# A change to a kernel

A Trainium2 kernel in Tile. Each change is traced through the code before it is run; then its result is given, and at the end why.

## The inputs

From the reference program:

~~~python
D_MODEL = 1024
BATCH = 1
SEQ = 256
DEPTH = 1
N_MEM = 256
HEAD_DIM = 64
FOX_HEADS = D_MODEL // HEAD_DIM
FOX_W = FOX_HEADS * HEAD_DIM
SB_HEADS = D_MODEL // HEAD_DIM
SB_W = SB_HEADS * HEAD_DIM
LRU_W = D_MODEL
LRU_BLOCKS = D_MODEL // HEAD_DIM
LRU_BW = LRU_W // LRU_BLOCKS
LRU_CONV = 4
LRU_C = 8.0
MEM_HEADS = 4
MEM_HD = D_MODEL // MEM_HEADS
MEM_W = MEM_HEADS * MEM_HD
N_BRANCH = 4
BRANCH_W = D_MODEL
D_FF = ((8 * D_MODEL // 3 + 255) // 256) * 256
FFN_CONV = 3
Q_BLOCK = 128
EPS = 1e-6
N_IN = 3 * FOX_W + FOX_HEADS + 2 * LRU_W + 3 * SB_W + MEM_W + N_BRANCH * D_MODEL
DEPTH_2 = 2
GRID_W = 64
CTX_LEN = 256
N_HEADS = 8
N_KV_HEADS = 2
HEAD_DIM_2 = 128
Q_PER_KV = N_HEADS // N_KV_HEADS
ROPE_THETA = 10000.0
GLA_HEADS = 4
GLA_DK = D_MODEL // 2 // GLA_HEADS
GLA_DV = D_MODEL // GLA_HEADS
GLA_RANK = 16
GLA_TAU = 16.0
GLA_CHUNK = 64
CONV_CH = D_MODEL
CONV_WIDTH = 31
D_FF_2 = -(-8 * D_MODEL // (3 * 256)) * 256
ALPHA = (2.0 * DEPTH_2) ** 0.25
def setup_inputs(seed=0):
    out = dict(first_inputs(seed))
    for name, value in second_inputs(seed + 1).items():
        if name != "x":
            out[name + "_2"] = value
    return out
def setup_inputs(seed=0):
    import zlib
    import numpy as np
    out = dict(_drawn_inputs(seed))
    spreads = {}
    factors = {'attn_norm_g': 6.676,
     'mem_norm_g': 8.0,
     'fox_q_norm_g': 8.0,
     'fox_k_norm_g': 8.0,
     'lru_conv_b': 5.65,
     'lru_b_a': 8.0,
     'lru_b_x': 8.0,
     'mem_q_norm_g': 8.0,
     'mem_k_norm_g': 8.0,
     'b_gate': 8.0,
     'ffn_norm_g': 4.93,
     'ffn_conv_b': 8.0,
     'ctx_2': 8.0,
     'c_ctx_2': 8.0,
     'b_ada_2': 6.706,
     'q_norm_2': 8.0,
     'k_norm_2': 8.0,
     'w_att_o_2': 7.4,
     'gla_w_a2_2': 8.0,
     'gla_b_a_2': 8.0,
     'gla_norm_2': 8.0,
     'conv_b_dw_2': 8.0,
     'conv_ln_g_2': 8.0,
     'conv_ln_b_2': 8.0}
    for name, (base, spread) in spreads.items():
        noise = np.random.default_rng([zlib.crc32(name.encode()), seed]).standard_normal(out[name].shape)
        drawn = base * np.exp(spread * noise) if base else spread * noise
        out[name] = jnp.asarray(drawn.astype(out[name].dtype))
    for name, factor in factors.items():
        out[name] = (out[name] * factor).astype(out[name].dtype)
    return out
~~~

## The kernel

This version passes the check below. Parts that the changes do not touch are left out, as marked.

~~~python
import math
from contextlib import ExitStack, contextmanager
from itertools import chain
import numpy as np
import concourse.bass as bass
import concourse.tile as tile
from concourse import mybir
F32 = mybir.dt.float32
F32R = mybir.dt.float32r
I32 = mybir.dt.int32
U8 = mybir.dt.uint8
AF = mybir.ActivationFunctionType
ALU = mybir.AluOpType
AX = mybir.AxisListType
P = 128
D = 1024
T = 256
KT = 8
FT = 22
EPS = 1e-6
ALPHA = 4.0 ** 0.25
# ... lines 22 to 24 left out
for _n, _w in (("foxq", D), ("foxk", D), ("foxv", D), ("foxf", 16), ("lrux", D), ("lrug", D),
               ("sbq", D), ("sbk", D), ("sbv", D), ("memq", D), ("gates", 4 * D)):
    C1[_n] = (_o, _o + _w)
    _o += _w
C2 = {}
_o = 0
for _n, _w in (("k", 256), ("v", 256), ("kg", 512), ("vg", D), ("glr", 32), ("q", D), ("qg", 512),
# ... lines 32 to 39 stand in the diff
         ("foxq", "F", 8), ("foxk", "F", 8), ("foxv", "V", 8),
         ("sbq", "F", 8), ("sbk", "F", 8), ("sbv", "V", 8), ("memq", "F", 8)]
    p += [(f"gb{n}", "F", 16) for n in range(4)]
    p += [("out", "F", 8), ("gu", "F", 2 * FT), ("dn", "D", 24)]
    for l in range(2):
# ... lines 45 to 51 stand in the diff
        o += n
    return pos, o
POS, NUNITS = _plan()
PV = {}
_o = 0
for _n, _w in (("attn_g", 8), ("mem_g", 8), ("bf", 1), ("fqg", 2), ("fkg", 2), ("lcw", 32), ("lcb", 8), ("lba", 8),
               ("lbx", 8), ("lam", 8), ("mqg", 2), ("mkg", 2), ("bgate", 32), ("ffn_g", 8), ("fcw", 66), ("fcb", 22),
               *[(f"{n}{l}", w) for l in range(2) for n, w in (
                   ("qn", 1), ("kn", 1), ("gn", 2), ("dw", 248), ("dwb", 8), ("clg", 8), ("clb", 8),
                   ("l1g", 8), ("l1b", 8), ("l2g", 8), ("l2b", 8), ("bada", 48))],
               ("c", 16)):
    PV[_n] = (_o, _o + _w)
    _o += _w
# ... lines 65 to 71 stand in the diff
CB = {}
_o = 0
for _n, _w in (("b64", P), ("nT", P), ("nones", P), ("cmask", T), ("smask", P), ("samask", P)):
    CB[_n] = (_o, _o + _w)
    _o += _w
NCB = _o
def _consts():
    c = np.zeros((P, NCC), np.float32)
    c1 = np.zeros((P, NCB), np.float32)
    i = np.arange(P)
    def put(n, v):
        d, t = (c, CC) if n in CC else (c1, CB)
        d[:, t[n][0]:t[n][1]] = v
    put("ident", np.eye(P))
# ... lines 86 to 92 stand in the diff
    put("smask", (i[:, None] < i[None]).astype(np.float32))
    put("samask", np.where(i[:, None] < i[None], 0.0, -BIG))
    t = np.arange(T)
    inv = 10000.0 ** (-np.arange(0, 64, 2, dtype=np.float32) / np.float32(64))
    inv = inv.astype(np.float32)
    ang = np.concatenate([(t // 64).astype(np.float32)[:, None] * inv, (t % 64).astype(np.float32)[:, None] * inv], -1)
    co, si = np.cos(ang).T, np.sin(ang).T
    put("cosx", np.concatenate([co, co], 0))
    put("sinx", np.concatenate([-si, si], 0))
    g = np.zeros((P, len(LEVELS), P), np.float32)
    for n, s in enumerate(LEVELS):
# ... lines 104 to 108 left out
def _pack(x):
    ws = np.zeros((NUNITS, P, 1024), np.float32)
    def f(m):
        return m.reshape(KT, P, m.shape[1] // P, P).transpose(2, 1, 0, 3)
    def putf(name, m):
        u = f(m)
        ws[POS[name]:POS[name] + len(u)] = u.reshape(len(u), P, 1024)
    def putpair(name, a, b):
        u = np.stack([f(a), f(b)], 1)
        u = u.reshape(-1, P, 1024)
        ws[POS[name]:POS[name] + len(u)] = u
    def putv(name, m):
# ... lines 121 to 137 stand in the diff
    putv("memv", wk[:, D:])
    for n in ("lrux", "lrug", "foxq", "foxk", "sbq", "sbk", "memq"):
        putf(n, w[:, slice(*C1[n])])
    for n in ("foxv", "sbv"):
        putv(n, w[:, slice(*C1[n])])
    g = w[:, slice(*C1["gates"])]
    for n in range(4):
        putpair(f"gb{n}", g[:, n * D:(n + 1) * D], x["w_branch"][0, n])
# ... lines 146 to 152 stand in the diff
        def col(n):
            return w[:, slice(*C2[n])]
        def per_head(m):
            return m.reshape(D, -1, P)[:, :, order].reshape(D, -1)
# ... lines 157 to 161 left out
        putv(f"vg{l}", col("vg"))
        gl = np.zeros((D, P), np.float32)
# ... lines 164 to 166 left out
        glu = col("glu")
        putpair(f"glu{l}", glu[:, D:], glu[:, :D])
        ga = col("gates")
        for n, o in enumerate(("w_att_o_2", "w_gla_o_2", "w_conv_o_2")):
# ... lines 171 to 177 stand in the diff
        v = v.reshape(-1, P).T
        a, b = PV[n]
        pv[:, a:a + v.shape[1]] = v
    vec("attn_g", x["attn_norm_g"][0])
    vec("mem_g", x["mem_norm_g"][0])
    pv[:16, PV["bf"][0]] = x["b_forget"][0]
    for n, k in (("fqg", "fox_q_norm_g"), ("fkg", "fox_k_norm_g")):
        pv[:64, PV[n][0]] = x[k][0]
        pv[64:, PV[n][0] + 1] = x[k][0]
# ... lines 187 to 210 left out
    cc = np.stack([x["c_2"][0].reshape(KT, P), x["c_ctx_2"].reshape(KT, P)], -1)
    pv[:, PV["c"][0]:PV["c"][1]] = cc.transpose(1, 0, 2).reshape(P, 16)
    wl = np.zeros((P, 2, KT, P), np.float32)
# ... lines 214 to 217 left out
    wff = x["w_in"][0][:, slice(*C1["foxf"])].reshape(KT, P, 16).transpose(1, 0, 2)
# ... lines 219 to 225 left out
    tok = np.stack([fm(x["x"][0]), fm(x["mem"][0]), fm(x["ctx_2"][0])])
# ... lines 227 to 231 left out
def run(*gens):
    for g in gens:
        for _ in g:
            pass
def step(g, n):
    for _ in range(n):
        if next(g, g) is g:
            return False
    return True
def weave(*parts):
    live = list(parts)
    while live:
        live = [(g, n) for g, n in live if step(g, n)]
# ... lines 245 to 255 left out
class Builder:
    AHEAD = 2
    def __init__(self, tc, a, ctx, order=None):
        self.tc, self.nc, self.a, self.ctx = tc, tc.nc, a, ctx
        self.n_lo = 0
        self.lo_pool = (3, 5)
        self.order, self.asked, self.ready = order, [], []
        self.n_ready = 0
# ... lines 264 to 269 stand in the diff
        self.stp = ep(name="stp", bufs=1, space=bass.MemoryType.PSUM)
    def act(self, out, in_, f=AF.Copy, **k):
        return self.nc.scalar.activation(out, in_, f, **k)
    def tt(self, out, a, b, op, eng=None):
        return (eng or self.nc.vector).tensor_tensor(out=out, in0=a, in1=b, op=op)
    def stt(self, out, a, s, b, op0, op1):
        return self.nc.vector.scalar_tensor_tensor(out=out, in0=a, scalar=s, in1=b, op0=op0, op1=op1)
# ... lines 277 to 279 left out
    def mm(self, out, l, r, start=True, stop=True, **k):
# ... lines 281 to 290 left out
    def cst(self, n):
        if n in CC:
            return self.cc[:, slice(*CC[n])]
        return self.cb[:, slice(*CB[n])]
    @contextmanager
    def pool(self, name, side=None):
        kw = {} if side is None else {"side": side}
        with self.tc.tile_pool(name=name, bufs=1, reuse_waits="tile", **kw) as p:
            yield p
    @contextmanager
    def phase(self, name, t1=6, t2=6, t4=0):
        old = getattr(self, "tmp", None)
        with self.pool(name) as p:
            self.tmp = (p, {"t1": t1, "t2": t2, "t4": t4})
            yield p
        self.tmp = old
    def t(self, name, w=T, rows=P):
        p, bufs = self.tmp
        tag = "t1" if w <= T else "t2" if w <= 512 else "t4"
        return p.tile([rows, w], F32, tag=tag, name=name, bufs=bufs[tag])
# ... lines 311 to 316 left out
    def split(self, src, hi, lo, eng=None):
        self.act(hi, src)
        self.tt(lo, src, hi.bitcast(F32), ALU.subtract, eng or self.lo_eng())
# ... lines 320 to 322 left out
    def unit(self, idx, n=1024):
        if self.order is None:
            self.asked.append((idx, n))
            return Null(), Null()
        assert self.order[len(self.asked)] == (idx, n)
        self.asked.append((idx, n))
        while self.n_ready < min(len(self.asked) + self.AHEAD, len(self.order)):
            self.ready.append(self.load(*self.order[self.n_ready]))
            self.n_ready += 1
        return self.ready.pop(0)
    def load(self, idx, n):
        raw = self.wp.tile([P, 1024], F32, tag="raw", name="raw", bufs=3)
# ... lines 335 to 340 left out
    def mm3(self, o, w, x, nk, xk, first=True, last=True):
        hi, lo = w
        xh, xl = x
        c = lambda t, k: t[:, k * P:(k + 1) * P]
        for k in range(nk):
            self.mm(o, c(hi, k), xh(xk + k), start=first and k == 0, stop=False)
        for k in range(nk):
            self.mm(o, c(hi, k), xl(xk + k), start=False, stop=False)
        for k in range(nk):
            self.mm(o, c(lo, k), xh(xk + k), start=False, stop=last and k == nk - 1)
    def pair(self, name, i, h, n=2):
        hh, hl = h
        ps = self.mmp.tile([P, 512], F32, tag="mm", name="mm")
# ... lines 354 to 357 left out
    def proj_pair(self, name, ft, ha, hb, N):
        out = []
        ps = None
        for j, (hh, hl) in enumerate((ha, hb)):
            if N == 512 or j == 0:
                ps = self.mmp.tile([P, 512], F32, tag="mm", name="mm")
            o = ps[:, :N] if N == 512 else ps[:, j * N:(j + 1) * N]
            w = self.unit(POS[name] + 2 * ft + j)
            self.mm3(o, w, (lambda k, hh=hh: hh[:, k], lambda k, hl=hl: hl[:, k]), KT, 0)
            out.append(o)
        return out
    def tok(self, name, c, h):
        hh, hl = h
        w = [self.unit(POS[name] + 2 * c + j) for j in range(2)]
        ps = self.mmp.tile([P, 512], F32, tag="mm", name="mm")
        for t in range(2):
            n = 0
            for x, part in ((hh, 0), (hl, 0), (hh, 1)):
                for k in range(KT):
                    wk = w[k // 4][part][:, (k % 4) * T:(k % 4 + 1) * T]
                    self.mm(ps[:, t * T:(t + 1) * T], x[:, k, t * P:(t + 1) * P], wk, start=n == 0, stop=n == 23)
                    n += 1
        return ps.rearrange("p (t c) -> p t c", t=2)
    def rsqrt(self, ps, w, n):
        v, r, t = self.t("nv", w), self.t("nr", w), self.t("nt", w)
        self.ts(v, ps, 1.0 / n, EPS, ALU.mult, ALU.add)
        self.ts(r.bitcast(I32), v.bitcast(I32), -0.5, float(0x5F377000), ALU.mult, ALU.add)
        for c in (1.5009, 1.5000006):
            self.tt(t, r, r, ALU.mult)
            self.stt(t, t, -0.5, v, ALU.mult, ALU.mult)
# ... lines 388 to 394 stand in the diff
        ps = self.st()[:, :T]
        self.mm(ps, self.ones(), s)
        return ps
    def total_sq(self, x):
        ps = self.st()[:, :T]
        for f in range(0, KT, 4):
# ... lines 401 to 403 left out
            self.tt(a, a, b, ALU.add)
            for j in range(2):
                self.mm(ps, self.ones(), a[:, j * T:(j + 1) * T], start=f + j == 0, stop=f + j == 5)
        return ps
    def rms_h(self, x, g, hh, hl):
        r = self.rsqrt(self.total_sq(x), T, D)
        for f in range(KT):
            t = self.t("ht")
            self.stt(t, x[:, f], self.pvc(g, f), r, ALU.mult, ALU.mult)
            self.split(t, hh[:, f], hl[:, f])
# ... lines 414 to 417 left out
    def modulate(self, x, xc, sc, sh, hh, hl):
        r = self.ln_core(x, xc)
        for f in range(KT):
            t = self.t("ht")
            self.stt(t, xc[:, f], sc[:, f:f + 1], r, ALU.mult, ALU.mult)
            self.act(hh[:, f], t, AF.Identity, bias=sh[:, f:f + 1])
            self.stt(hl[:, f], t, sh[:, f:f + 1], hh[:, f].bitcast(F32), ALU.add, ALU.subtract)
    def post(self, z, g, b):
        r = self.ln_core(z, z)
        for f in range(KT):
            t = self.t("ht")
            self.stt(t, z[:, f], self.pvc(g, f), r, ALU.mult, ALU.mult)
            self.act(z[:, f], t, AF.Identity, bias=self.pvc(b, f))
    def attend(self, q, segs, vt, nd, evac):
        nk = len(segs) * T
        nkt = nk // P
        prs = []
        for qt in range(2):
# ... lines 436 to 442 left out
            self.act(pr[:, :nk], ps[:, :nk], AF.Exp, bias=nm, accum_out=sm)
            self.nc.vector.reciprocal(rs, sm)
            self.ts(pr[:, :nk], pr[:, :nk], rs, None, ALU.mult)
            prs.append(pr)
        pts = []
        for i in range(0, nkt, 2):
            ps = self.ps("pt")
            for kt in range(i, i + 2):
                for qt in range(2):
                    o = (kt - i) * T + qt * P
                    self.nc.tensor.transpose(ps[:, o:o + P], prs[qt][:, kt * P:(kt + 1) * P], self.cst("ident"))
            pt = self.t("ptsb", 512)
            (self.act if i == 0 else self.nc.vector.tensor_copy)(pt, ps)
            pts.append(pt)
        ov = self.ps("av")
        for d in range(nd):
            for kt in range(nkt):
# ... lines 460 to 498 stand in the diff
            weave((fox, 2), (self.branch(1, h, yl, acc, False), 1))
            ys = newy()
            stick = self.stick(h, ys, bp)
            step(stick, 3)
            bf = self.branch(0, h, yf, acc, False)
            weave((stick, 3), (bf, 1))
            run(bf)
            run(self.branch(2, h, ys, acc, False))
            mx = newy()
# ... lines 508 to 518 stand in the diff
                self.act(gp[:, 2:], pg)
                c = self.t("cv")
                w = lambda i: self.pvc("fcw", i * FT + ft)
                self.ts(c, gp[:, 0:T], w(0), self.pvc("fcb", ft), ALU.mult, ALU.add)
                self.stt(c, gp[:, 1:1 + T], w(1), c, ALU.mult, ALU.add)
# ... lines 524 to 530 stand in the diff
        for f in range(KT):
            self.act(mx[0][:, f], acc[:, f], scale=0.5)
            self.stt(mx[1][:, f], acc[:, f], 0.5, mx[0][:, f].bitcast(F32), ALU.mult, ALU.subtract)
    def gated(self, name, ft, h, y, acc, first, bias):
        pg, py = self.proj_pair(name, ft, h, y, T)
        t = self.t("gt")
        self.act(t, pg, AF.Tanh, bias=bias, scale=0.5)
        if first:
            self.stt(acc[:, ft], t, 1.0, py, ALU.add, ALU.mult)
        else:
            self.stt(t, t, 1.0, py, ALU.add, ALU.mult)
            self.tt(acc[:, ft], acc[:, ft], t, ALU.add, self.nc.gpsimd)
    def branch(self, n, h, y, acc, first):
        for ft in range(KT):
            self.gated(f"gb{n}", ft, h, y, acc, first, self.hbg[:, n * 8 + ft:n * 8 + ft + 1])
            yield
    def mem_kv(self, mh, mk, mv):
        for f in range(0, KT, 2):
            self.mem_norm(self.pair("memk", f, mh), mk[:, f:f + 2], self.pvs("mkg"))
            yield
            self.act(mv[:, :, f * P:f * P + T], self.tok("memv", f // 2, mh))
            yield
    def mem(self, h, mk, mv, y):
        for f in range(0, KT, 2):
            mq = self.t("mq", 512).rearrange("p (f n) -> p f n", n=T)
            self.mem_norm(self.pair("memq", f, h), mq, self.mqg)
            self.attend([mq[:, 0], mq[:, 1]], [[mk[:, f], mk[:, f + 1]]],
                        lambda kt, d: mv[:, kt, (f + d) * P:(f + d + 1) * P], 2,
                        lambda ov: [self.psplit(ov[:, d * T:(d + 1) * T], y[0][:, f + d], y[1][:, f + d])
                                    for d in range(2)])
            yield
    def mem_norm(self, ps, out, g):
        raw, sq = self.t("hraw", 512), self.t("hsq", 512)
# ... lines 564 to 571 left out
    def lru(self, h, y, bp):
        nc = self.nc
        for f in range(0, KT, 2):
            ps = self.pair("lrux", f, h)
            xc = bp.tile([P, 2, T], F32, tag="xc", name="xc", bufs=2)
# ... lines 577 to 598 left out
    def lru_tile(self, f, xc, ga, y):
        nc = self.nc
        ps = self.ps("lr")
# ... lines 602 to 608 left out
        self.act(av, nl, AF.Exp, scale=-1.0)
# ... lines 610 to 613 left out
        self.tt(ix, ix, th, ALU.mult)
        nc.vector.tensor_tensor_scan(out=th, data0=av, data1=ix, initial=0.0, op0=ALU.mult, op1=ALU.add)
        self.stt(th, th, 0.25, ga, ALU.mult, ALU.mult)
        self.split(th, y[0][:, f], y[1][:, f])
    def fox(self, h, y, bp):
        nc = self.nc
        ps = self.st()
        wf = self.wff
        n = 0
        for x, w in ((h[0], wf[0]), (h[1], wf[0]), (h[0], wf[1])):
            for k in range(KT):
                self.mm(ps[:16, :T], w[:, k * 16:(k + 1) * 16], x[:, k], start=n == 0, stop=n == 23)
                n += 1
        z, e = self.t("fz", rows=16), self.t("fe", rows=16)
        ncf = bp.tile([16, T], F32, tag="ncf", name="ncf")
        self.act(z, ps[:16, :T], AF.Identity, bias=self.pvc("bf")[:16])
# ... lines 630 to 636 stand in the diff
        def norm(ps, tag, g):
            raw, sq = self.t("hraw", 512), self.t("hsq", 512)
            self.act(raw, ps)
            self.act(sq, ps, AF.Square)
            st = self.st()
            self.mm(st, self.cst("b64"), sq)
            r = self.rsqrt(st, 512, 64)
            out = [bp.tile([P, 2, T], F32, tag=f"{tag}{i}", name=f"{tag}{i}", bufs=2) for i in range(2)]
            for i in range(2):
                self.stt(flat(out[i]), raw, g[:, i:i + 1], r, ALU.mult, ALU.mult)
            return out
        spare = (64, 0)
        for f in range(0, KT, 2):
            qz = norm(self.pair("foxq", f, h), "qz", self.fqg)
            for i, row in enumerate(spare):
                nc.gpsimd.memset(qz[i][row:row + 1], 1.0)
            yield
# ... lines 654 to 682 left out
                nc.tensor.transpose(pt[:, o:o + P], s[:, c:c + P], self.cst("ident"))
# ... lines 684 to 688 left out
        self.act(out, out, AF.Exp, scale=-1.0)
# ... lines 690 to 701 left out
    def stick(self, h, y, bp):
        nc = self.nc
        for f in range(0, KT, 2):
# ... lines 705 to 714 left out
            for j in range(2):
                pts = [self.stick_head(qz[half][:, j], k[:, j]) for half in range(2)]
                self.av_pair(y, f + j, v, j, pts)
                yield
    def stick_head(self, q, k):
# ... lines 720 to 722 left out
        self.mm(z[:, :T], k[:, :P], q)
        self.mm(z[:, T:384], k[:, P:], q[:, P:], start=False, skip_group_check=True)
        e = self.t("se", 384)
        self.softplus_abs(e, z[:, :384])
        self.stt(e, z[:, :384], 0.0, e, ALU.max, ALU.add)
        self.tt(dg(e), dg(e), self.cst("smask").unsqueeze(1).to_broadcast([P, 2, P]), ALU.mult, nc.gpsimd)
        kw = dict(start=False, stop=True, skip_group_check=True)
        self.mm(z[:, :T], self.cst("nT"), e[:, :T], **kw)
        self.mm(z[:, P:T], self.cst("nones"), e[:, T:384], **kw)
        self.mm(z[:, T:384], self.cst("nT"), e[:, T:384], **kw)
        w = self.t("sw", 384)
        self.tt(dg(w), dg(z[:, :384]), self.cst("samask").unsqueeze(1).to_broadcast([P, 2, P]), ALU.add)
# ... lines 735 to 778 stand in the diff
                if k < KT - 1:
                    yield
            s = self.cp.tile([P, T], F32, tag="adas", name="adas")
            self.act(s, ps[:, :T])
            pt = ps[:, T:]
            for b in range(2):
                nc.tensor.transpose(pt[:, b * P:(b + 1) * P], s[:, b * P:(b + 1) * P], self.cst("ident"))
            for v in range(2):
                src = pt.rearrange("p (b j c) -> p j b c", b=2, j=4)[:, :, :, v]
                o = PV[f"bada{l}"][0] + g * 8
                self.tt(out[v][:, g * 8:(g + 1) * 8].rearrange("p (j b) -> p j b", b=2), src,
                        self.pv[:, o:o + 8].rearrange("p (j b) -> p j b", b=2), ALU.add)
# ... lines 791 to 793 left out
            yield
    def qk_norm(self, ps, out, g):
        raw, sq = self.t("hraw", 512), self.t("hsq", 512)
# ... lines 797 to 809 left out
    def gla_in(self, l, h, bp, with_q):
# ... lines 811 to 813 left out
        vg = [None, None]
# ... lines 815 to 822 left out
        def pair(hp):
# ... lines 824 to 829 left out
            vg[hp] = bp.tile([P, 2, 512], F32, tag="vg", name="vg", bufs=2)
# ... lines 831 to 834 left out
    def kv_in(self, l, h, bp, tag=""):
# ... lines 836 to 838 left out
        self.act(vt, self.tok(f"v{l}", 0, h))
        return kt, vt
    def gates_cum(self, glr, hp):
        nc = self.nc
        cum = self.t("cum", 1024).rearrange("p (d h n) -> p d h n", d=2, h=2)
        for d in range(2):
            ps = self.ps("gz")
            for i in range(2):
                hd = 2 * hp + i
                self.mm(ps[:, i * T:(i + 1) * T], self.w2[:, d, hd * P:(hd + 1) * P], glr)
            e = self.t("ge", 512)
            self.softplus_abs(e, ps)
            self.stt(e, ps, 0.0, e, ALU.min, ALU.subtract)
            for i in range(2):
# ... lines 853 to 859 stand in the diff
        nc = self.nc
        cum = self.gates_cum(glr, hp)
        yield
        if new_S is not None:
            self.gla_state(hp, qk, vg, cum, new_S)
            yield
        qkp = qk[:, 2 * hp:2 * hp + 2]
# ... lines 867 to 869 left out
        for li, sz in enumerate(LEVELS):
            nb = T // (2 * sz)
            F = self.t("gF", 1024).rearrange("p (h w n) -> p h w n", h=2, w=2)
            for i in range(2):
                v = lambda t: t.rearrange("p (b two s) -> p b two s", two=2, s=sz)
                B, C, FQ, FK = v(cum[:, 0, i]), v(cum[:, 1, i]), v(F[:, i, 0]), v(F[:, i, 1])
# ... lines 876 to 896 left out
        ps = self.ps("ga").rearrange("p (h b n) -> p h b n", h=2, n=P)
# ... lines 898 to 933 left out
    def gla_state(self, hp, qk, vg, cum, S):
# ... lines 935 to 938 left out
        self.act(w, w, AF.Exp, scale=1.0 / 16.0)
        for d in range(2):
            self.tt(w[:, d], w[:, d], qk[:, 2 * hp:2 * hp + 2, 1], ALU.mult)
        for i in range(2):
            hd = 2 * hp + i
            pt = self.ps("gt")
            for d in range(2):
                for jt in range(2):
                    c = (2 * d + jt) * P
                    nc.tensor.transpose(pt[:, c:c + P], w[:, d, i, jt * P:(jt + 1) * P], self.cst("ident"))
            kt = self.t("gkt", 512)
            self.act(kt, pt)
            ps = self.ps("gs").rearrange("p (d n) -> p d n", d=2)
            for d in range(2):
                for jt in range(2):
                    c = (2 * d + jt) * P
# ... lines 955 to 965 stand in the diff
                     for c in "hl")
    def ctx_memory(self, l, h, bp, keep):
        qk, vg, glr, gates, pairs = self.gla_in(l, h, bp, False)
        S = keep.tile([P, 2, 4, T], F32, tag="ct", name="S")
        run(gates, pairs[0])
        cum = self.gates_cum(glr, 0)
        self.gla_state(0, qk, vg, cum, S)
        run(pairs[1])
        cum = self.gates_cum(glr, 1)
        self.gla_state(1, qk, vg, cum, S)
        kt, vt = self.kv_in(l, h, keep)
        return kt, vt, S
    def attention(self, l, h, y, kt, vt, mem, bp):
        nd = 1
        for f in range(0, KT, 2):
            q = bp.tile([P, 2, T], F32, tag="q", name="q", bufs=2)
# ... lines 982 to 993 left out
        for ft, yp in enumerate(yps):
# ... lines 995 to 1002 left out
    def glu(self, l, h, yps):
        nc = self.nc
        for ft, yp in enumerate(yps):
            pg, pa = self.proj_pair(f"glu{l}", ft, h, h, T)
            t = self.t("gt")
            self.act(t, pg, AF.Tanh, scale=0.5)
            nc.gpsimd.memset(yp[:, :15], 0.0)
            nc.gpsimd.memset(yp[:, 15 + T:], 0.0)
            self.stt(yp[:, 15:15 + T], t, 1.0, pa, ALU.add, ALU.mult)
            yield
    def mix(self, l, h, x, ada, mem, bp, keep, then=None):
        nc = self.nc
        self.act(x, x, scale=ALPHA)
        qk, vg, glr, gates, pairs = self.gla_in(l, h, bp, True)
        S = mem[2] if mem else None
        new_S = None if mem else keep.tile([P, 2, 4, T], F32, tag="S", name="S")
        gla = [self.gla_pair(l, hp, qk, vg, glr, S, new_S) for hp in range(2)]
        run(gates)
        kt, vt = self.kv_in(l, h, bp if mem else keep, "x" if mem else "")
        if mem:
            self.rope(kt)
# ... lines 1024 to 1031 stand in the diff
                yield
        att = self.attention(l, h, ya, kt, vt, mem, bp)
        conv = self.conv(l, yps, ca)
        side = chain(pairs[0], self.glu(l, h, yps), pairs[1])
        step(att, 1)
        for i in range(16):
            step(att, 1)
            step(side, 1)
            if i >= 4:
                step(gla[0], 1)
# ... lines 1042 to 1047 stand in the diff
            step(g0, 1)
            step(conv, 2)
        run(gla[1], g0)
        yg = newy()
        for f in range(0, KT, 2):
# ... lines 1053 to 1055 left out
            for j in range(2):
                sj = s[:, j * T:(j + 1) * T]
                self.tt(sj, sj, qk[:, f // 2, j], ALU.mult, nc.gpsimd)
                self.split(sj, yg[0][:, f + j], yg[1][:, f + j])
            step(conv, 2)
        g1 = gated(1, yg)
        step(g1, 3)
        run(conv)
        yc = newy()
        r = self.ln_core(ca, ca)
        for f in range(KT):
            t = self.t("ht")
            self.stt(t, ca[:, f], self.pvc(f"clg{l}", f), r, ALU.mult, ALU.mult)
            self.act(t, t, AF.Silu, bias=self.pvc(f"clb{l}", f))
            self.split(t, yc[0][:, f], yc[1][:, f])
        run(g1, gated(2, yc))
# ... lines 1072 to 1074 left out
        self.halve(acc, mx)
        for f in range(0, KT, 2):
            ps = self.pair(f"out{l}", f, mx)
            for j in range(2):
                self.stt(x[:, f + j], ps[:, j * T:(j + 1) * T], ada[:, 16 + f + j:17 + f + j], x[:, f + j],
# ... lines 1080 to 1119 stand in the diff
            self.ts(t, self.pvs(n), 0.5, None, ALU.mult)
        self.spl, e = c("spl", 8), c("spe", 8)
        self.softplus_abs(e, self.pvs("lam"))
        self.ts(self.spl, self.pvs("lam"), 0.0, None, ALU.min)
        self.tt(self.spl, e, self.spl, ALU.subtract)
        self.ts(self.spl, self.spl, 4.0, None, ALU.mult)
        self.fqg = c("fqgs", 2)
        self.ts(self.fqg, self.pvs("fqg"), 0.125, None, ALU.mult)
        self.mqg = c("mqgs", 2)
        self.ts(self.mqg, self.pvs("mqg"), 1.0 / 16.0, None, ALU.mult)
        self.qns = c("qns", 2)
        for l in range(2):
            self.ts(self.qns[:, l:l + 1], self.pvc(f"qn{l}"), P ** -0.5, None, ALU.mult)
        self.hm = c("hm", 2)
        nc.gpsimd.memset(self.hm, 0.0)
        nc.gpsimd.memset(self.hm[:64, 0:1], 0.125)
        nc.gpsimd.memset(self.hm[64:, 1:2], 0.125)
        for l in range(2):
            self.ts(self.pvs(f"dw{l}"), self.pvs(f"dw{l}"), 0.5, None, ALU.mult)
        self.sc = cp.tile([P, KT, 32], F32, tag="sc", name="sc")
        nc.gpsimd.memset(self.sc, 0.0)
        self.act(self.sc[:, :, 0:2], self.pvs("c").rearrange("p (k v) -> p k v", v=2), AF.Silu)
class Tiles:
    def __init__(self, t):
        self.t = t
    def __getitem__(self, i):
        return self.t[i[1]][(i[0],) + i[2:]]
def program(tc, a, out, stage, order):
    nc = tc.nc
    with ExitStack() as ctx:
        b = Builder(tc, a, ctx, order)
# ... lines 1151 to 1184 stand in the diff
def build(tc, a, out, stage="all"):
    order = program(Null(), Null(), Null(), stage, None)
    program(tc, a, out, stage, order)
def kernel(**inputs):
    import concourse.bacc as _bacc
    from concourse.bass_utils import run_bass_kernel_spmd as _run
# ... lines 1191 to 1199 left out
    return np.ascontiguousarray(got.transpose(2, 1, 0).reshape(1, T, D))
~~~

## The check

Each version is built for the chip and then run in the instruction-level simulator with its race detector on. The run must end, and the outputs must be finite and agree with the reference within bounds. A version can fail by a data race, a semaphore race, a deadlock, NaN or inf, wrong values, a read of memory that it has not written, or a refusal by the build. The simulator fills memory that was never written with NaN and refuses most reads of bytes that still belong to an earlier tile. Tile gives a tile its slot at its first write; tiles of one tag take their slots in the order in which the code first writes them, while other ready work may be reordered; a deadlock over slots is found when the kernel is built. The race detector takes semaphore waits and drains, with what follows from them, as order. Queue order serves between TensorE's matmuls and transposes, except in the row-tile case below; on another engine it does not order a compute instruction's write after an earlier compute instruction's read, whatever the distance. It also counts as data races, when nothing orders them, two engines on one PSUM bank and 32-partition quadrant, reads included; two matmuls from different row tiles of one tiling mode into one bank and quadrant; and two Pool instructions in which different Q7 cores both read or both write the same 16 partitions, the cores being counted from each operand's start partition. A wait on an engine's compute instruction covers its earlier compute instructions. Most reads of SBUF or PSUM bytes last written under another tensor's name are refused, padding included.

## Change 1, to the kernel above

~~~diff
--- before.py
+++ after.py
@@ -32,8 +32,7 @@
                ("r", D), ("glu", 2 * D), ("gates", 3 * D)):
     C2[_n] = (_o, _o + _w)
     _o += _w
-HALVES = ((6, 5), (6, 5))
-WHOLE = ((8, 8, 6),)
+CHUNKS = (8, 8, 6)
 LEVELS = (128, 64, 32, 16, 8, 4, 2, 1)
 def _plan():
     p = [("memk", "F", 8), ("memv", "V", 8), ("lrux", "F", 8), ("lrug", "F", 8),
@@ -45,7 +44,7 @@
         p += [(f"k{l}", "F", 2), (f"v{l}", "V", 2), (f"kg{l}", "F", 4), (f"vg{l}", "V", 8), (f"glr{l}", "F", 1),
               (f"q{l}", "F", 8), (f"qg{l}", "F", 4), (f"r{l}", "F", 8), (f"glu{l}", "F", 16)]
         p += [(f"gb{n}_{l}", "F", 16) for n in range(3)]
-        p += [(f"out{l}", "F", 8), (f"gu{l}", "F", 2 * FT), (f"dn{l}", "D", 32 if l == 0 else 24)]
+        p += [(f"out{l}", "F", 8), (f"gu{l}", "F", 2 * FT), (f"dn{l}", "D", 24)]
     pos, o = {}, 0
     for name, _, n in p:
         pos[name] = o
@@ -65,7 +64,7 @@
 NPV = _o
 CC = {}
 _o = 0
-for _n, _w in (("ident", P), ("ones", T), ("cosx", T), ("sinx", T)):
+for _n, _w in (("ident", P), ("cosx", T), ("sinx", T)):
     CC[_n] = (_o, _o + _w)
     _o += _w
 NCC = _o
@@ -86,7 +85,6 @@
     put("b64", i[:, None] // 64 == i[None] // 64)
     put("nT", -(i[:, None] >= i[None]).astype(np.float32))
     put("nones", -1.0)
-    put("ones", 1.0)
     m = np.zeros((P, T), np.float32)
     m[:, P:] = np.where(i[None] <= i[:, None], 0.0, -BIG)
     put("cmask", m)
@@ -121,17 +119,15 @@
         n = m.shape[1] // T
         u = m.reshape(2, 4, P, n, T).transpose(3, 0, 2, 1, 4).reshape(2 * n, P, 1024)
         ws[POS[name]:POS[name] + len(u)] = u
-    def putd(name, m, sets):
-        o, k0 = POS[name], 0
-        for chunks in sets:
-            for ft in range(KT):
-                k = k0
-                for n in chunks:
-                    blk = m[k * P:(k + n) * P, ft * P:(ft + 1) * P]
-                    ws[o, :, :n * P] = blk.reshape(n, P, P).transpose(1, 0, 2).reshape(P, n * P)
-                    k += n
-                    o += 1
-            k0 += sum(chunks)
+    def putd(name, m):
+        o = POS[name]
+        for ft in range(KT):
+            k = 0
+            for n in CHUNKS:
+                blk = m[k * P:(k + n) * P, ft * P:(ft + 1) * P]
+                ws[o, :, :n * P] = blk.reshape(n, P, P).transpose(1, 0, 2).reshape(P, n * P)
+                k += n
+                o += 1
     w = x["w_in"][0]
     wk = x["w_mem_kv"][0]
     putf("memk", wk[:, :D])
@@ -146,7 +142,7 @@
     putf("out", x["w_out"][0])
     up = x["w_up"][0]
     putpair("gu", up[:, :FT * P], up[:, FT * P:])
-    putd("dn", x["w_down"][0], WHOLE)
+    putd("dn", x["w_down"][0])
     order = np.concatenate([np.arange(0, P, 2), np.arange(1, P, 2)])
     for l in range(2):
         w = x["w_in_2"][l]
@@ -171,7 +167,7 @@
             putpair(f"gb{n}_{l}", ga[:, n * D:(n + 1) * D], x[o][l])
         putf(f"out{l}", x["w_out_2"][l])
         putpair(f"gu{l}", x["w_ff_gate_2"][l], x["w_ff_up_2"][l])
-        putd(f"dn{l}", x["w_ff_down_2"][l], HALVES if l == 0 else WHOLE)
+        putd(f"dn{l}", x["w_ff_down_2"][l])
     wa = x["w_ada_2"].reshape(2, KT, P, 6, 1024).transpose(0, 3, 1, 2, 4).reshape(96, P, 1024)
     pv = np.zeros((P, NPV), np.float32)
     def vec(n, v):
@@ -264,6 +260,12 @@
         ep = lambda **k: ctx.enter_context(tc.tile_pool(**k))
         self.cp = ep(name="cp", bufs=1)
         self.wp = ep(name="wp", bufs=3)
+        cp = self.cp
+        self.cc = cp.tile([P, NCC], F32, tag="cc", name="cc")
+        self.pv = cp.tile([P, NPV], F32, tag="pv", name="pv")
+        self.gm = cp.tile([P, len(LEVELS), P], U8, tag="gm", name="gm")
+        self.ones_t = cp.tile([P, T], F32, tag="ones", name="ones")
+        self.nc.gpsimd.memset(self.ones_t, 1.0)
         self.mmp = ep(name="mmp", bufs=3, space=bass.MemoryType.PSUM)
         self.adp = ep(name="adp", bufs=1, space=bass.MemoryType.PSUM)
         self.atp = ep(name="atp", bufs=3, space=bass.MemoryType.PSUM)
@@ -388,7 +390,7 @@
             self.stt(r, t, c, r, ALU.add, ALU.mult)
         return r
     def ones(self):
-        return self.cst("ones")[:, :P]
+        return self.ones_t[:, :P]
     def total(self, x):
         s = self.t("fsum")
         self.nc.vector.tensor_reduce(out=s, in_=x.rearrange("p f n -> p n f"), axis=AX.X, op=ALU.add)
@@ -460,39 +462,50 @@
                 self.mm(ov[:, d * T:(d + 1) * T], vt(kt, d), pts[kt // 2][:, kt % 2 * T:kt % 2 * T + T], start=kt == 0,
                         stop=kt == nkt - 1)
         evac(ov)
-    def block1(self, xt, fill):
+    def block1(self, xt, ct):
         nc = self.nc
         with self.pool("b1") as bp, self.phase("b1t", t1=7, t2=7):
-            hh = bp.tile([P, KT, T], F32R, tag="hh", name="hh")
-            hl = bp.tile([P, KT, T], F32R, tag="hl", name="hl")
-            h = (hh, hl)
             def newy():
                 return tuple(Tiles([bp.tile([P, T], F32R, tag="y" + c, name="y" + c, bufs=16) for _ in range(KT)])
                              for c in "hl")
-            self.cb = bp.tile([P, NCB], F32, tag="cb", name="cb")
             memt = bp.tile([P, KT, T], F32, tag="acc", name="memt")
-            nc.sync.dma_start(memt, self.a["tok"][1])
+            for i in range(0, KT, 2):
+                nc.sync.dma_start(memt[:, i:i + 2], self.a["tok"][1, :, i:i + 2])
+            nc.sync.dma_start(self.pv, self.a["pv"])
             mh = newy()
             self.rms_h(memt, "mem_g", *mh)
-            self.rms_h(xt, "attn_g", hh, hl)
+            mk = bp.tile([P, KT, T], F32, tag="mk", name="mk")
+            mv = bp.tile([P, 2, D], F32, tag="mv", name="mv")
+            kv = self.mem_kv(mh, mk, mv)
+            step(kv, 1)
+            nc.sync.dma_start(xt, self.a["tok"][0])
+            h = self.new_h()
+            self.rms_h(xt, "attn_g", *h)
+            self.setup()
+            self.cb = bp.tile([P, NCB], F32, tag="cb", name="cb")
+            nc.sync.dma_start(self.cb, self.a["cst1"])
             wr = self.t("wfr", P)
-            nc.scalar.dma_start(self.cb, self.a["cst1"])
-            nc.scalar.dma_start(wr, self.a["wff"].rearrange("p k c -> p (k c)"))
+            nc.sync.dma_start(wr, self.a["wff"].rearrange("p k c -> p (k c)"))
             self.wff = [bp.tile([P, P], F32R, tag=f"wff{q}", name=f"wff{q}") for q in "hl"]
             self.split(wr, *self.wff, eng=nc.vector)
-            mk = bp.tile([P, KT, T], F32, tag="mk", name="mk")
-            mv = bp.tile([P, 2, D], F32, tag="mv", name="mv")
-            run(self.mem_kv(mh, mk, mv))
+            run(kv)
+            nc.sync.dma_start(ct, self.a["tok"][2])
             acc = bp.tile([P, KT, T], F32, tag="acc", name="acc")
             ym = newy()
-            mem = self.mem(h, mk, mv, ym)
-            run(mem)
+            run(self.mem(h, mk, mv, ym))
             self.wl = bp.tile([P, 2, KT, P], F32, tag="mk", name="wl")
-            nc.scalar.dma_start(self.wl, self.a["wl"])
+            nc.sync.dma_start(self.wl, self.a["wl"])
+            gf = bp.tile([P, len(LEVELS), P], F32, tag="mv", name="gf")
+            nc.sync.dma_start(gf, self.a["gm"])
+            nc.vector.tensor_copy(self.gm, gf)
             yl = newy()
             lru = self.lru(h, yl, bp)
             step(lru, 1)
-            weave((self.branch(3, h, ym, acc, True), 1), (lru, 1))
+            b3 = self.branch(3, h, ym, acc, True)
+            for _ in range(8):
+                step(b3, 1)
+                step(lru, 1)
+            run(b3, lru)
             yf = newy()
             fox = self.fox(h, yf, bp)
             step(fox, 3)
@@ -508,11 +521,9 @@
             self.halve(acc, mx)
             for f in range(0, KT, 2):
                 self.residual(xt, self.pair("out", f, mx), f)
-        with self.pool("b1f") as bp, self.phase("b1ft", t1=10, t2=4):
-            hh = bp.tile([P, KT, T], F32R, tag="hh", name="hh")
-            hl = bp.tile([P, KT, T], F32R, tag="hl", name="hl")
-            self.rms_h(xt, "ffn_g", hh, hl)
-            step(fill, 8)
+            h = self.new_h()
+            self.rms_h(xt, "ffn_g", *h)
+        with self.pool("b1f") as bp, self.phase("b1ft", t1=10, t2=6):
             def hidden(ft, pg):
                 gp = bp.tile([P, 2 + T], F32, tag="gp", name="gp", bufs=3)
                 nc.gpsimd.memset(gp[:, :2], 0.0)
@@ -524,7 +535,8 @@
                 self.stt(c, gp[:, 2:2 + T], w(2), c, ALU.mult, ALU.add)
                 self.act(c, c, AF.Silu)
                 return c
-            self.ffn("gu", "dn", (hh, hl), T, WHOLE, hidden, lambda ps, f, si: self.residual(xt, ps, f), bp)
+            self.fp = bp
+            yield from self.ffn("gu", "dn", h, hidden, lambda ps, f: self.residual(xt, ps, f), bp)
     def residual(self, xt, ps, ft):
         self.tt(xt[:, ft:ft + 2], ps.rearrange("p (f n) -> p f n", n=T), xt[:, ft:ft + 2], ALU.add)
     def halve(self, acc, mx):
@@ -630,7 +642,7 @@
         self.softplus_abs(e, z)
         self.ts(z, z, 0.0, None, ALU.min)
         self.tt(e, e, z, ALU.subtract)
-        nc.vector.tensor_tensor_scan(out=ncf, data0=self.cst("ones")[:16], data1=e, initial=0.0, op0=ALU.mult,
+        nc.vector.tensor_tensor_scan(out=ncf, data0=self.ones_t[:16], data1=e, initial=0.0, op0=ALU.mult,
                                      op1=ALU.add)
         cm = self.cst("cmask")
         rows = ((0, P), (P, 384))
@@ -735,44 +747,46 @@
         self.act(dg(w), dg(w), AF.Exp)
         self.act(w[:, P:T], z[:, P:T], AF.Exp)
         return w
-    def ffn(self, gu, dn, h, N, sets, hidden, down, bp):
-        hb = 13 if N == 512 else 22
+    def ffn(self, gu, dn, h, hidden, down, bp):
+        hid = []
+        for ft in range(FT):
+            pg, pu = self.proj_pair(gu, ft, h, h, T)
+            s = hidden(ft, pg)
+            self.tt(s, s, pu, ALU.mult)
+            a = bp.tile([P, T], F32R, tag="hidh", name="hidh", bufs=FT)
+            b = bp.tile([P, T], F32R, tag="hidl", name="hidl", bufs=FT)
+            self.split(s, a, b)
+            hid.append((a, b))
+            yield
         base = POS[dn]
-        ft = 0
-        for si, chunks in enumerate(sets):
-            nk = sum(chunks)
-            hid = []
-            for _ in range(nk):
-                pg, pu = self.proj_pair(gu, ft, h, h, N)
-                s = hidden(ft, pg)
-                self.tt(s, s, pu, ALU.mult)
-                a = bp.tile([P, N], F32R, tag="hidh", name="hidh", bufs=hb)
-                b = bp.tile([P, N], F32R, tag="hidl", name="hidl", bufs=hb)
-                self.split(s, a, b)
-                hid.append((a, b))
-                ft += 1
-            g = 512 // N
-            for f in range(0, KT, g):
-                ps = self.mmp.tile([P, 512], F32, tag="mm", name="mm")
-                for j in range(g):
-                    k = 0
-                    for ci, n in enumerate(chunks):
-                        w = self.unit(base, n * P)
-                        base += 1
-                        self.mm3(ps[:, j * N:(j + 1) * N], w, (lambda q: hid[q][0], lambda q: hid[q][1]), n, k,
-                                 first=ci == 0, last=ci == len(chunks) - 1)
-                        k += n
-                down(ps, f, si)
+        for f in range(0, KT, 2):
+            ps = self.mmp.tile([P, 512], F32, tag="mm", name="mm")
+            for j in range(2):
+                k = 0
+                for n in CHUNKS:
+                    w = self.unit(base, n * P)
+                    base += 1
+                    self.mm3(ps[:, j * T:(j + 1) * T], w, (lambda q: hid[q][0], lambda q: hid[q][1]), n, k,
+                             first=k == 0, last=k + n == FT)
+                    k += n
+            down(ps, f)
+            yield
     def ada(self, l):
         out = [self.cp.tile([P, 48], F32, tag=f"ada{l}{v}", name=f"ada{l}{v}") for v in range(2)]
         return out, self.ada_steps(l, out)
     def ada_steps(self, l, out):
         nc = self.nc
+        raws = []
+        n = 0
         for g in range(6):
             ps = self.adp.tile([P, 512], F32, tag="ad", name="ad")
             for k in range(KT):
-                raw = self.wp.tile([P, 1024], F32, tag="raw", name="wada", bufs=3)
-                nc.sync.dma_start(raw, self.a["wa"][l * 48 + g * KT + k])
+                while len(raws) < 4 and n < self.span:
+                    raw = self.fp.tile([P, 1024], F32, tag="wada", name="wada", bufs=4)
+                    nc.sync.dma_start(raw, self.a["wa"][l * 48 + n])
+                    raws.append(raw)
+                    n += 1
+                raw = raws.pop(0)
                 for j in range(4):
                     self.mm(ps[j * 32:(j + 1) * 32, :T], self.sc[:, k], raw[:, j * T:(j + 1) * T], start=k == 0,
                             stop=k == KT - 1)
@@ -853,7 +867,7 @@
                 o, a = cum[:, d, i], e[:, i * T:(i + 1) * T]
                 if d:
                     o, a = o[:, ::-1], a[:, ::-1]
-                nc.vector.tensor_tensor_scan(out=o, data0=self.cst("ones"), data1=a, initial=0.0, op0=ALU.mult,
+                nc.vector.tensor_tensor_scan(out=o, data0=self.ones_t, data1=a, initial=0.0, op0=ALU.mult,
                                              op1=ALU.add)
         return cum
     def gla_pair(self, l, hp, qk, vg, glr, S, new_S):
@@ -955,11 +969,12 @@
                     self.mm(ps[:, d], kt[:, c:c + P], vg[hp][:, jt, i * T:(i + 1) * T], start=jt == 0,
                             stop=jt == 1)
             self.act(S[:, :, hd], ps)
-    def new_h(self, bp):
-        return tuple(bp.tile([P, KT, T], F32R, tag="h" + c, name="h" + c) for c in "hl")
-    def modulated(self, x, ada, bp, h):
-        xc = bp.tile([P, KT, T], F32, tag="D", name="xc")
-        self.modulate(x, xc, ada[:, 8:16], ada[:, 0:8], *h)
+    def new_h(self, pool=None):
+        return tuple((pool or self.hp).tile([P, KT, T], F32R, tag="h" + c, name="h" + c) for c in "hl")
+    def modulated(self, x, ada, j, h=None):
+        h = h or self.new_h()
+        xc = self.hp.tile([P, KT, T], F32, tag="D", name="xc")
+        self.modulate(x, xc, ada[:, j * 8 + 8:j * 8 + 16], ada[:, j * 8:j * 8 + 8], *h)
         return h
     def new_y(self, bp):
         return tuple(Tiles([bp.tile([P, T], F32R, tag="y" + c, name="y" + c, bufs=12) for _ in range(KT)])
@@ -1024,8 +1039,8 @@
         yps = [bp.tile([P, T + 30], F32, tag="yp", name="yp", bufs=8) for _ in range(KT)]
         newy = lambda: self.new_y(bp)
         ya = newy()
-        ca = bp.tile([P, KT, T], F32, tag="D", name="ca")
-        acc = bp.tile([P, KT, T], F32, tag="acc", name="acc")
+        ca = self.hp.tile([P, KT, T], F32, tag="D", name="ca")
+        acc = None
         def gated(n, y):
             for ft in range(KT):
                 self.gated(f"gb{n}_{l}", ft, h, y, acc, n == 0, 0.0)
@@ -1042,6 +1057,12 @@
             if i >= 6:
                 step(conv, 1)
         run(att, side, gla[0])
+        acc = bp.tile([P, 4, T], F32, tag="vg", name="acc", bufs=2)
+        acc = [acc[:, f] for f in range(4)]
+        for _ in range(2):
+            a = bp.tile([P, 2, T], F32, tag="q", name="acc", bufs=2)
+            acc += [a[:, 0], a[:, 1]]
+        acc = Tiles(acc)
         g0 = gated(0, ya)
         for _ in range(8):
             step(gla[1], 2)
@@ -1080,40 +1101,20 @@
                          ALU.mult, ALU.add)
         self.post(x, f"l1g{l}", f"l1b{l}")
         return kt, vt, new_S
-    def layer_ffn(self, l, xs, mods, bp, fill):
-        ns = len(xs)
-        N = ns * T
-        hh = bp.tile([P, KT, N], F32R, tag="hh", name="hh")
-        hl = bp.tile([P, KT, N], F32R, tag="hl", name="hl")
-        for s in range(ns):
-            c = slice(s * T, (s + 1) * T)
-            xc = bp.tile([P, KT, T], F32, tag="xc", name="xc", bufs=ns)
-            self.modulate(xs[s], xc, mods[s][:, 32:40], mods[s][:, 24:32], hh[:, :, c], hl[:, :, c])
-            self.act(xs[s], xs[s], scale=ALPHA)
-        fill()
+    def layer_ffn(self, l, h, x, ada, bp):
+        self.act(x, x, scale=ALPHA)
         def hidden(ft, pg):
-            t = self.t("cv", N)
+            t = self.t("cv")
             self.act(t, pg, AF.Silu)
             return t
-        def down(ps, f, si):
+        def down(ps, f):
             for j in range(2):
-                fi, s = (f + j, 0) if N == T else (f, j)
-                self.stt(xs[s][:, fi], ps[:, j * T:(j + 1) * T], mods[s][:, 40 + fi:41 + fi], xs[s][:, fi],
+                self.stt(x[:, f + j], ps[:, j * T:(j + 1) * T], ada[:, 40 + f + j:41 + f + j], x[:, f + j],
                          ALU.mult, ALU.add)
-        self.ffn(f"gu{l}", f"dn{l}", (hh, hl), N, HALVES if l == 0 else WHOLE, hidden, down, bp)
-    def setup(self, xt, ct):
+        return self.ffn(f"gu{l}", f"dn{l}", h, hidden, down, bp)
+    def setup(self):
         nc, cp = self.nc, self.cp
-        self.cc = cp.tile([P, NCC], F32, tag="cc", name="cc")
-        self.pv = cp.tile([P, NPV], F32, tag="pv", name="pv")
-        nc.scalar.dma_start(self.pv, self.a["pv"])
-        nc.scalar.dma_start(self.cc, self.a["cst"])
-        nc.sync.dma_start(xt, self.a["tok"][0])
-        nc.scalar.dma_start(ct, self.a["tok"][2])
-        self.gm = cp.tile([P, len(LEVELS), P], U8, tag="gm", name="gm")
-        with self.pool("gmf") as p:
-            gf = p.tile([P, len(LEVELS), P], F32, tag="gf", name="gf")
-            nc.scalar.dma_start(gf, self.a["gm"])
-            nc.vector.tensor_copy(self.gm, gf)
+        nc.sync.dma_start(self.cc, self.a["cst"])
         c = lambda n, w: cp.tile([P, w], F32, tag=n, name=n)
         self.hbg, self.hba, self.hbx = c("hbg", 32), c("hba", 8), c("hbx", 8)
         for t, n in ((self.hbg, "bgate"), (self.hba, "lba"), (self.hbx, "lbx")):
@@ -1151,34 +1152,54 @@
         rp = ctx.enter_context(b.pool("xp", "right"))
         xt = rp.tile([P, KT, T], F32, tag="xt", name="xt")
         ct = rp.tile([P, KT, T], F32, tag="ct", name="ct")
-        b.setup(xt, ct)
-        ada0, fill0 = b.ada(0)
-        ada1, fill1 = b.ada(1)
-        if stage in ("all", "b1"):
-            b.block1(xt, fill0)
+        b.hp = ctx.enter_context(b.pool("hp"))
+        (ax0, ac0), fill0 = b.ada(0)
+        (ax1, ac1), fill1 = b.ada(1)
+        ffn = b.block1(xt, ct)
+        b.span = 48
+        for i in range(16):
+            step(ffn, 1)
+            step(fill0, 3)
+        run(fill0)
+        step(ffn, 6)
+        if stage == "all":
+            h = b.modulated(ct, ac0, 0)
+        run(ffn)
         if stage == "b1":
             nc.sync.dma_start(out, xt)
             return b.asked
-        run(fill0)
-        with b.pool("m0") as bp, b.phase("m0t", t1=5, t2=6, t4=3):
-            h = b.modulated(ct, ada0[1], bp, b.new_h(bp))
-            nxt = []
-            mem = b.mix(0, h, ct, ada0[1], None, bp, bp,
-                        lambda: nxt.append(b.modulated(xt, ada0[0], bp, b.new_h(bp))))
-            b.mix(0, nxt[0], xt, ada0[0], mem, bp, bp)
-        with b.pool("f0") as bp, b.phase("f0t", t1=7, t2=4):
-            b.layer_ffn(0, [ct, xt], [ada0[1], ada0[0]], bp, lambda: step(fill1, 24))
-        with b.pool("m1") as bp, b.phase("m1t", t1=5, t2=6, t4=3):
-            b.post(ct, "l2g0", "l2b0")
-            hc = b.modulated(ct, ada1[1], bp, b.new_y(bp))
-            step(fill1, 8)
-            b.post(xt, "l2g0", "l2b0")
-            h = b.modulated(xt, ada1[0], bp, b.new_h(bp))
-            mem = b.ctx_memory(1, hc, bp, rp)
-            step(fill1, 8)
-            b.mix(1, h, xt, ada1[0], mem, bp, bp)
-        with b.pool("f1") as bp, b.phase("f1t", t1=7, t2=4):
-            b.layer_ffn(1, [xt], [ada1[0]], bp, lambda: run(fill1))
+        nxt = []
+        with b.pool("m0") as bp, b.phase("m0t", t1=7, t2=8, t4=3):
+            mem = b.mix(0, h, ct, ac0, None, bp, bp, lambda: nxt.append(b.modulated(xt, ax0, 0)))
+            b.mix(0, nxt[0], xt, ax0, mem, bp, bp, lambda: nxt.append(b.modulated(ct, ac0, 24 // 8)))
+        with b.pool("h2") as h2:
+            with b.pool("f0") as bp, b.phase("f0t", t1=10, t2=6):
+                b.fp = bp
+                b.span = 32
+                ffn = b.layer_ffn(0, nxt[1], ct, ac0, bp)
+                for i in range(FT):
+                    step(ffn, 1)
+                    step(fill1, 1)
+                h = b.modulated(xt, ax0, 3)
+                run(ffn)
+                b.post(ct, "l2g0", "l2b0")
+                hc = b.modulated(ct, ac1, 0, b.new_h(h2))
+                ffn = b.layer_ffn(0, h, xt, ax0, bp)
+                for i in range(10):
+                    step(ffn, 1)
+                    step(fill1, 1)
+                run(ffn)
+            with b.pool("m1") as bp, b.phase("m1t", t1=7, t2=8, t4=3):
+                b.post(xt, "l2g0", "l2b0")
+                h = b.modulated(xt, ax1, 0)
+                mem = b.ctx_memory(1, hc, bp, rp)
+                b.mix(1, h, xt, ax1, mem, bp, bp)
+        with b.pool("f1") as bp, b.phase("f1t", t1=10, t2=6):
+            b.fp = bp
+            b.span = 48
+            run(fill1)
+            h = b.modulated(xt, ax1, 3)
+            run(b.layer_ffn(1, h, xt, ax1, bp))
             b.post(xt, "l2g1", "l2b1")
         nc.sync.dma_start(out, xt)
         return b.asked
~~~

### Trace

1. The hunks, in order.
 - HALVES and WHOLE become `CHUNKS = (8, 8, 6)`. `dn0` shrinks from 32 to 24 units, and `putd` loses its `sets` argument.
 - "ones" leaves CC. The tile `ones_t` [128, 256] replaces it, filled by a Pool memset in `__init__`, where `cc`, `pv` and `gm` are now also created.
 - `block1` becomes a generator. It takes over the loads of `memt` (four pieces), `pv`, `xt`, `cc`, `cb`, `wff`, `ct`, `wl` and `gf`, all on the sync queue. `h` moves to pool `hp`, and `gf` takes tag "mv".
 - `ffn` becomes a generator with N = 256 only and tags hidh/hidl of 22 buffers. `ada_steps` prefetches four tiles of tag "wada" from `self.fp`, bounded by `self.span`.
 - `new_h` and `modulated` use `hp`, with tags hh, hl and D. In `mix`, `ca` goes to D of `hp`, and `acc` goes to one "vg" and two "q" tiles.
 - `layer_ffn` handles one stream. `setup` shrinks. `program` interleaves the generators and adds pool `h2`; m0/m1 temporaries rise to t1=7, t2=8.

2. Down-weight packing. `dn` takes 8 column tiles times 3 chunks = 24 units, which matches `"D", 24`. In `ffn` the chunks start at k = 0, 8, 16. `first=k == 0` holds only at 0, and `last=k + n == FT` only at 16 + 6 = 22. `base` advances through ft*3 + chunk, the order in which `putd` writes. Running layer 0 twice starts again at `POS[dn]`, and `unit` compares against an order recorded by the same program, so the assertion holds.

3. The two halves of a bank in `ffn`: j = 0 finishes its whole accumulation before j = 1 starts with `start=True`. By the Trainium skill's PSUM page a first matmul clears bits over the bank, not data. The finished half therefore survives.

4. `ones_t`. All printed readers change: `ones()`, the fox scan (`[:16]`) and the `gates_cum` scan. The memset in `__init__` precedes every one and covers all 256 columns; Pool writes SBUF, which is legal. CC loses 1 KiB and `ones_t` adds 1 KiB.

5. Early constants in block1. Is something read before it is loaded? `rms_h(memt, "mem_g")` reads `pv`, whose DMA is traced before it, and `ones_t`. `step(kv, 1)` runs `pair("memk")` and `mem_norm` with `pvs("mkg")` before `cc` is loaded and before `self.cb` exists. The body of `mem_norm` is partly left out; its heads are 256 wide, two whole tiles, so the per-64 mask `b64` would not suit it. The first printed transpose with "ident" is in `attend`, after `setup()`. `self.mqg` is used by `mem`, also after `setup()`. The scaling of `dw` columns happens after the `pv` DMA. No printed read comes early.

6. `self.sc` for the modulation matmuls: `b.ada(0)` only makes tile handles and a generator. The first `step(ffn, 1)` runs block1 up to the first yield inside `ffn`, hence through `setup()` and through `self.fp = bp`. Only then does `step(fill0, 3)` begin.

7. `ada_steps` by hand. Each g yields seven times within k and once at its end, so 8 per g and 48 in all. First trip: four loads n = 0..3, pop tile 0, matmuls. Second trip: load n = 4 reuses the slot of tile 0, whose readers are already traced. With span 48, 16 × 3 steps and `run(fill0)` finish it while b1f is open.
 For `fill1` with span 32: 22 + 10 = 32 steps end g = 3, n stops at 32 and `raws` is empty. No tile of f0 is carried into f1; there span is 48 and `self.fp` is new.

8. Are the modulation columns there in time? `modulated(ct, ac1, 0)` needs columns 0:16, so g = 0, 1: done at step 16 of the 22 taken. `mix(1)` reads 16:24, done at step 24 of 32. In f1, j = 3 needs 24:40 and the gate 40:48; `run(fill1)` precedes both. For layer 0 all 48 columns exist before `modulated(ct, ac0, 0)`.

9. Single-buffer hh/hl in `hp`: can a new h displace one still needed? In block1's ffn, steps 1 to 16 are hidden tiles 0..15 and six more reach tile 21. The last read of h is thus traced before `modulated(ct, ac0, 0)` writes. The remaining yields use only `hid`. In f0, 22 steps likewise end the hidden part before `modulated(xt, ax0, 3)`. `hc` goes to `h2`, so it does not evict xt's h, which the next `layer_ffn` reads. In m1, `modulated(xt, ax1, 0)` follows the whole xt ffn. No cycle appears.

10. Tag D: `xc` is dead once `modulate` ends, and `ca` is written later by conv. The point in `mix` where `then` is called is left out. Before the change the callback already took hh, hl and D as single-buffer tags beside h and `ca`, so the pressure on those slots has the same form, now in `hp`. The second callback reads `ct`, finished by the first mix's `post`, with j = 24 // 8 = 3.

11. Scaling order: `layer_ffn` is an ordinary function, so `self.act(x, x, scale=ALPHA)` is emitted at the call. Each h comes from the unscaled x first: `nxt[1]` before the ct call, `modulated(xt, ax0, 3)` before the xt call, and the same in f1. The residual therefore keeps its value.

12. `acc` in slots of vg and q. vg[0] is last read by gla[0], vg[1] by gla[1]. `run(att, side, gla[0])` ends before acc's first write, so the third vg tile can take vg[0]'s slot while gla[1] keeps vg[1]. Attention has written its four q tiles and ended, so the two extra q tiles wait only on traced reads. `acc = [acc[:, f] for f in range(4)]` evaluates the tile before rebinding. The closure `gated` reads `acc` when it runs, after assignment. Sizes agree: [128, 4, 256] equals [128, 2, 512], and q is [128, 2, 256]. Branch 0 runs with `first` true for all eight ft before branch 1 reads, so no foreign bytes are read. In the second mix vg[0] takes the other slot and vg[1] waits for the halving of acc, which is traced before.

13. `gf` in "mv": 4 KiB in an 8 KiB slot, first written after `run(self.mem(...))`, fully covered by the DMA, then copied. `wl` in "mk" is likewise. Both loads wait on mem; the weights that mem needs were requested earlier in the code, so the sync queue closes no cycle.

14. Pools: b1f opens in the first ffn step and closes in `run(ffn)`; no pool opens between. `h2` encloses f0 and m1. Rp's "ct" slot goes to S after ct's last read, by `modulated(ct, ac1, 0)`.

15. Space. f0 holds 44 KiB of hidden tiles, 16 of wada and 22 of temporaries, against 52 of hidden tiles before, with `h` and `xc` also smaller. m1 is the tight one: relative to the old m1 it gains `h2` (16) and temporaries (2·2 + 2·1 = 6) and loses `acc` (8), a growth of 14 KiB. The old m0 also held S (8 KiB) and the context's `kt` and `vt` (2 KiB each) in its own pool, so the new m1 is about 2 KiB above a size known to fit. The exact total cannot be formed, as `gla_in` and `load` are partly left out; a rough sum lands slightly under the 208 KiB that the Trainium skill's SBUF page gives as usable.

16. Weighing. The riskiest new access is acc in vg's slot, closed by `run(att, side, gla[0])` before it. The remaining doubts are the unseen total for m1, which would be a build refusal, and the unseen body of `mem_norm`. No printed line shows a fault, so the forecast is that the version passes.

Verdict before the run: it passes the check (chance of passing: 77 in 100).

### Result

The version passed the check.

## Why change 1 passed

A near version read memory that it had not written, or went out of bounds:

~~~text
RuntimeError: Attempt to read data for sbuf tensor ada10_88 (id: 14) accessed memory that's uninitialized
~~~

From that version to this one:

~~~diff
--- before.py
+++ after.py
@@ -1190,14 +1190,14 @@
                     step(fill1, 1)
                 run(ffn)
+            with b.pool("m1") as bp, b.phase("m1t", t1=7, t2=8, t4=3):
                 b.post(xt, "l2g0", "l2b0")
                 h = b.modulated(xt, ax1, 0)
-            with b.pool("m1") as bp, b.phase("m1t", t1=7, t2=8, t4=3):
                 mem = b.ctx_memory(1, hc, bp, rp)
                 b.mix(1, h, xt, ax1, mem, bp, bp)
-                h = b.modulated(xt, ax1, 3)
         with b.pool("f1") as bp, b.phase("f1t", t1=10, t2=6):
             b.fp = bp
             b.span = 48
             run(fill1)
+            h = b.modulated(xt, ax1, 3)
             run(b.layer_ffn(1, h, xt, ax1, bp))
             b.post(xt, "l2g1", "l2b1")
~~~

The version holds because `run(fill1)` stands before `h = b.modulated(xt, ax1, 3)` in the `f1` pool. `modulated` with j = 3 passes `ada[:, 32:40]` as scale and `ada[:, 24:32]` as shift. Each group g of `ada_steps` writes `out[v][:, g * 8:(g + 1) * 8]` and takes 8 steps (seven yields inside k, one at the end). Within `f0`, `fill1` takes 22 + 10 = 32 steps, so groups 0 to 3 are done and columns 0:32 are written.

The near version called `h = b.modulated(xt, ax1, 3)` at the end of `m1`, before `run(fill1)`. Columns 32:40, written by group 4, did not exist yet. The message names `ada10_88`, which `ada{l}{v}` makes layer 1, stream 0: `ax1`. The refused read is likely the first `stt` in `modulate`, which takes `sc[:, f:f + 1]`; the message does not name the instruction.

The deciding rule is the check's own, confirmed by the message: most reads of bytes never written are refused; and Tile orders a tile read only after writes already traced. The move of `b.modulated(xt, ax1, 0)` into the phase does not touch these columns, since j = 0 reads 0:16.

On a chip. No chip run of this version is shown, and a pass in the simulator leaves that open.

The trace in hindsight. The forecast was right. Step 8 decided it: "`run(fill1)` precedes both" is what the near version lacked for the j = 3 read; its gate read in `layer_ffn` still came after `run(fill1)`. Its counts recompute: columns 0:16 after 16 steps, 16:24 after 24, 0:32 after 32, and 24:48 needed in `f1`. Step 1 is false about the loads: block1 "takes over the loads of `memt`", `cb`, `wff` and `wl`, yet these four already stood in `block1`; only `pv`, `xt`, `ct` and `gf` came over from `setup`. The load of `cc`, which step 1 also lists, stays in `setup` (`nc.sync.dma_start(self.cc, self.a["cst"])`), which block1 now calls. Step 5 guessed at `mem_norm`'s mask, step 10 left the callback point open, and step 15 rested on an unformed total. The pass settles that the build finds room and no slot cycle and that the simulator meets no unwritten read.

To carry over. When a generator that fills columns in groups is spread over other work, count its steps up to each reader and compare with the columns that reader slices, especially when a reader is moved across the call that finishes the generator.
